# A change to a kernel

A Trainium2 kernel in raw Bass. Each change is traced through the code before it is run; then its result is given, and at the end why.

## The inputs

From the reference program:

~~~python
D_MODEL = 1024
BATCH = 1
SEQ = 512
DEPTH = 1
HEAD_DIM = 64
A_HEADS = 6
A_PATTERNS = ((128, 1), (512, 4), (2048, 16))
A_BLOCK = 128
B_HEADS = 4
B_KEY_DIM = 128
B_VAL_DIM = 64
B_CHUNK = 64
C_HEADS = 6
C_BLOCK = 256
C_TOPK = 3
C_QCHUNK = 32
N_BUCKETS = 32
MAX_DISTANCE = 2048
D_FF = 2816
CONV_WIDTH = 3
PLE_DIM = 256
EPS = 1e-6
NEG_BIG = -1e30
A_WIDTH = A_HEADS * HEAD_DIM
B_QK_WIDTH = B_HEADS * B_KEY_DIM
B_V_WIDTH = B_HEADS * B_VAL_DIM
C_WIDTH = C_HEADS * HEAD_DIM
MIX_WIDTH = A_WIDTH + B_V_WIDTH + C_WIDTH
IN_SPLIT_SIZES = (A_WIDTH, A_WIDTH, A_WIDTH, B_QK_WIDTH, B_QK_WIDTH, B_V_WIDTH, B_V_WIDTH, C_WIDTH, C_WIDTH, C_WIDTH)
IN_WIDTH = sum(IN_SPLIT_SIZES)
kernel_name = 'hybrid_dilated_hgrn2_moba_convffn'
_drawn_inputs = setup_inputs
def setup_inputs(seed: int = 0) -> dict:
    key = jax.random.key(seed)
    ks = jax.random.split(key, 17)
    f32 = jnp.float32
    def nrm(k, shape, scale):
        return jax.random.normal(k, shape, f32) * scale
    def gain(k, shape):
        return 1.0 + 0.02 * jax.random.normal(k, shape, f32)
    return {
        'x': nrm(ks[0], (BATCH, SEQ, D_MODEL), 1.0),
        'p': nrm(ks[1], (DEPTH, BATCH, SEQ, PLE_DIM), 1.0),
        'rel_bias': nrm(ks[2], (A_HEADS + C_HEADS, N_BUCKETS), 0.5),
        'norm_mix': gain(ks[3], (DEPTH, D_MODEL)),
        'w_in': nrm(ks[4], (DEPTH, D_MODEL, IN_WIDTH), D_MODEL ** -0.5),
        'w_out': nrm(ks[5], (DEPTH, MIX_WIDTH, D_MODEL), MIX_WIDTH ** -0.5),
        'lower_bounds': nrm(ks[6], (DEPTH, B_QK_WIDTH), 0.1),
        'hgrn_gnorm': gain(ks[7], (DEPTH, B_VAL_DIM)),
        'norm_ffn': gain(ks[8], (DEPTH, D_MODEL)),
        'w_up': nrm(ks[9], (DEPTH, D_MODEL, 2 * D_FF), D_MODEL ** -0.5),
        'conv_w': nrm(ks[10], (DEPTH, CONV_WIDTH, 2 * D_FF), CONV_WIDTH ** -0.5),
        'conv_b': nrm(ks[11], (DEPTH, 2 * D_FF), 0.01),
        'w_down': nrm(ks[12], (DEPTH, D_FF, D_MODEL), D_FF ** -0.5),
        'norm_ple': gain(ks[13], (DEPTH, D_MODEL)),
        'w_pe': nrm(ks[14], (DEPTH, PLE_DIM, D_MODEL), PLE_DIM ** -0.5),
        'w_pg': nrm(ks[15], (DEPTH, D_MODEL, D_MODEL), D_MODEL ** -0.5),
        'norm_final': gain(ks[16], (D_MODEL,)),
    }
def setup_inputs(seed=0):
    import zlib
    import numpy as np
    out = dict(_drawn_inputs(seed))
    spreads = {}
    factors = {'norm_mix': 6.067,
     'hgrn_gnorm': 8.0,
     'norm_ffn': 15.294,
     'conv_b': 29.46,
     'norm_ple': 200.0,
     'norm_final': 23.335,
     'w_pg': 22.928,
     'p': 8.0,
     'w_pe': 8.0}
    for name, (base, spread) in spreads.items():
        noise = np.random.default_rng([zlib.crc32(name.encode()), seed]).standard_normal(out[name].shape)
        drawn = base * np.exp(spread * noise) if base else spread * noise
        out[name] = __import__('jax').numpy.asarray(drawn.astype(out[name].dtype))
    for name, factor in factors.items():
        out[name] = (out[name] * factor).astype(out[name].dtype)
    return out
~~~

## The kernel

This version passes the check below. Parts that the changes do not touch are left out, as marked.

~~~python
from contextlib import ExitStack
import numpy as np
import concourse.bass as bass
from concourse import mybir
ALU = mybir.AluOpType
ACT = mybir.ActivationFunctionType
F32 = mybir.dt.float32
F32R = mybir.dt.float32r
I32 = mybir.dt.int32
P = 128
SEQ = 512
D = 1024
KT = D // P
TT = SEQ // P
HEAD = 64
# ... lines 16 to 32 left out
UNITS = []
GROUPS = []
def _unit(matrix, k0, nk, c0, nc=P):
# ... lines 36 to 54 left out
PROJ = len(UNITS)
# ... lines 56 to 58 left out
UP = len(UNITS)
# ... lines 60 to 64 left out
DOWN = len(UNITS)
# ... lines 66 to 69 left out
PE_UNITS = len(UNITS)
for _c in range(2):
    _unit("w_pe", 0, PLE // P, _c * 512, 512)
PG = len(UNITS)
# ... lines 74 to 76 left out
N_UNITS = len(UNITS)
UP_PEELED, UP_ROUND = 8, 6
UP_PAIRS = UP_ROUND // 2
UP_ROUNDS = (2 * FT - UP_PEELED) // UP_ROUND
assert UP_PEELED + UP_ROUNDS * UP_ROUND == 2 * FT
RAW = 3
# ... lines 83 to 88 stand in the diff
ROUNDS = 2 * (LEVELS + 1)
def rounds_in(slot):
    return [n for n in range(ROUNDS) if ROUND_SLOT + n * ROUND_SLOTS // ROUNDS == slot]
def fills_of(n):
    return [n] if n // 2 < LEVELS else [2 * n - 2 * LEVELS, 2 * n - 2 * LEVELS + 1]
# ... lines 94 to 96 left out
B_OUT_SLOT = ROUND_SLOT + ROUND_SLOTS
# ... lines 98 to 100 left out
def tick_places(slot):
    return {PROJ - 1: (4, 5, 6, 7), PROJ: (1, 3, 4, 6), PROJ + 1: (0, 1, 2, 3)}.get(slot, (1, 3, 5, 7))
LAST_VALUES = 4
def values_place(slot):
    return 2
def ticks_in(slot):
    return [TT * TICK_SLOTS.index(slot) + i for i in range(TT)] if slot in TICK_SLOTS else []
def ticks_before_values(slot):
    here = sum(k <= values_place(slot) for k in tick_places(slot)) if slot in TICK_SLOTS else 0
# ... lines 110 to 115 stand in the diff
    return TT - 1 - n % (2 * TT) // 2
def rel_bucket(d):
    exact = N_BUCKETS // 2
    d = max(d, 0)
    if d < exact:
        return d
    return min(N_BUCKETS - 1, exact + int(np.log(d / exact) / np.log(MAX_DISTANCE / exact) * (N_BUCKETS - exact)))
def shape_constants():
    square = np.concatenate([np.eye(P), np.ones((P, P)), np.kron(np.eye(2), np.ones((HEAD, HEAD))), np.eye(P)[::-1]], 1)
# ... lines 125 to 145 left out
def build(nc, a, out):
    bias_dram = nc.dram_tensor("bias_table", [HEADS, TABLE], F32, kind="Internal").ap()
    with ExitStack() as ctx:
        def sb(name, shape, dt=F32, stack=ctx):
            return stack.enter_context(nc.sbuf_tensor(name, shape, dt))
        def sem(name):
            return ctx.enter_context(nc.semaphore(name))
        sb("before_x", [P, 32])
        x_t = sb("x_t", [P, KT, SEQ])
        h_hi = sb("h_hi", [P, KT, SEQ], F32R)
        h_lo = sb("h_lo", [P, KT, SEQ], F32R)
        raw = sb("raw", [P, RAW, 1024])
        w_hi = sb("w_hi", [P, SPLIT, 1024], F32R)
        w_lo = sb("w_lo", [P, SPLIT, 1024], F32R)
        square = sb("square", [P, 4 * P])
        ident, ones, half_ones, flip = (square[:, i * P:(i + 1) * P] for i in range(4))
# ... lines 162 to 164 left out
        vec_cols = sb("vec_cols", [P, 4 * KT + 1])
# ... lines 166 to 172 left out
        q_both = sb("q_both", [P, 3, 2, SEQ], F32R, mixing)
# ... lines 174 to 202 left out
        x_rows = sb("x_rows", [P, TT, D], F32, setup)
        vec_rows = sb("vec_rows", [4 * KT + 1, P], F32, setup)
# ... lines 205 to 222 left out
        banks = [ctx.enter_context(nc.psum_tensor(f"bank{i}", [P, 512], F32)) for i in range(8)]
        acc, score, turned, outs = banks[0:2], banks[2:4], banks[4:6], banks[6:8]
        PE_BANK = (2, 3, 6, 7)
        HALF_BANKS = ((banks[3], banks[7]), (banks[4], banks[5]))
        raw_full = [sem(f"raw_full{i}") for i in range(RAW)]
        whi_ready, wlo_ready, unit_done = sem("whi_ready"), sem("wlo_ready"), sem("unit_done")
# ... lines 229 to 235 stand in the diff
        x_kept_dve, x_kept_act = sem("x_kept_dve"), sem("x_kept_act")
        table_sum, table_ready, table_out = sem("table_sum"), sem("table_ready"), sem("table_out")
        x_turned, x_ready, sq_ready, sumsq_ready = (sem(s) for s in ("x_turned", "x_ready", "sq_ready", "sumsq_ready"))
        h_hi_ready, h_lo_ready = sem("h_hi_ready"), sem("h_lo_ready")
        rows_squared, newton, diag_ready, row_spread, r_ready = (
            sem(s) for s in ("rows_squared", "newton", "diag_ready", "row_spread", "r_ready"))
        squares_summed, root_chain, root_ready = sem("squares_summed"), sem("root_chain"), sem("root_ready")
        v_turned, v_ready = sem("v_turned"), sem("v_ready")
        z_chain, kin_arg, log_f, g_ready, kin_ready = (sem(s) for s in ("z_chain", "kin_arg", "log_f", "g_ready", "kin_ready"))
        f_ready, tot_ready, corner_zero, k_lo_blank = (sem(s) for s in ("f_ready", "tot_ready", "corner_zero", "k_lo_blank"))
        gate_ready, bq_ready = sem("gate_ready"), sem("bq_ready")
        qk_ready, b_spread = sem("qk_ready"), sem("b_spread")
        b_scored, b_kept, b_out, b_squared = (sem(s) for s in ("b_scored", "b_kept", "b_out", "b_squared"))
        b_summed, b_var, b_ln, b_rstd, b_newton = (sem(s) for s in ("b_summed", "b_var", "b_ln", "b_rstd", "b_newton"))
        b_normed, b_gated, b_hi_ready, b_mixed = (sem(s) for s in ("b_normed", "b_gated", "b_hi_ready", "b_mixed"))
        q_hi_ready, q_ready, k_hi_ready, k_ready = (sem(s) for s in ("q_hi_ready", "q_ready", "k_hi_ready", "k_ready"))
        bias_in = [sem("bias_in0"), sem("bias_in1")]
        scored, logits, exped, inverted, normed = (sem(s) for s in ("scored", "logits", "exped", "inverted", "normed"))
        probs_turned, probs_t_ready, weighted = (sem(s) for s in ("probs_turned", "probs_t_ready", "weighted"))
        mix_hi_ready, mix_ready = sem("mix_hi_ready"), sem("mix_ready")
# ... lines 256 to 267 left out
        GROUP_OF = {g[2]: i for i, g in enumerate(GROUPS)}
        GROUP_AT = {(g[0], g[1]): i for i, g in enumerate(GROUPS)}
        def wait_taken(eng, group, rnd=0):
            kind, index, _ = GROUPS[group]
            if kind == "x":
                eng.wait_ge(x_ready, index - KT + 1)
            else:
                eng.wait_ge(acc_taken, rnd * UP_ROUND + sum(g[0] != "x" for g in GROUPS[:group + 1]))
# ... lines 276 to 287 left out
        w_dram = {name: a[name][0] for name in ("w_in", "w_out", "w_up", "w_down", "w_pe", "w_pg")}
        @block.sync
        def _(sp):
            def load_unit(u, rnd=0):
                name, k0, nk, c0, ncol = UNITS[u]
                if u >= RAW:
                    sp.wait_ge(wlo_ready, rnd * UP_ROUND + (u - RAW + 1))
                src = w_dram[name][k0 * P:(k0 + nk) * P, bass.ds(rnd * (UP_PAIRS * P) + c0, ncol)]\
# ... lines 296 to 309 stand in the diff
            sp.dma_start(onehot[:, :], a["c_onehot"]).then_inc(table_in, 16)
            sp.dma_start(extra[:, :], a["c_extra"]).then_inc(table_in, 16)
            sp.dma_start(masks[:, :], a["c_masks"]).then_inc(masks_in, 16)
            for u in range(3, UP + UP_PEELED):
                load_unit(u)
            with sp.Fori(0, UP_ROUNDS, 1) as rnd:
                for u in range(UP + UP_PEELED, UP + UP_PEELED + UP_ROUND):
                    load_unit(u, rnd)
            for u in range(DOWN, N_UNITS):
                load_unit(u)
                if u == DOWN + RAW:
                    sp.wait_ge(prod_ready, FT)
                    sp.dma_start(p_rows, a["p"][0, 0].rearrange("(t p) c -> p t c", p=P)).then_inc(p_in, 16)
                if u == PG + RAW:
                    sp.wait_ge(unit_done, PE_UNITS)
                    sp.dma_start(gain_row[:, :], a["norm_final"].rearrange("(o d) -> o d", o=1).to_broadcast([P, D]))\
                      .then_inc(gain_in, 16)
            for t, done, count in ((0, y_dve, 1), (1, y_act, 1), (2, y_dve, 2), (3, y_act, 2)):
                sp.wait_ge(done, count)
                sp.dma_start(out[0, t * P:(t + 1) * P, :], y_rows[:, t, :]).then_inc(stored, 16)
            sp.wait_ge(stored, 16 * TT)
        @block.tensor
        def _(pe):
            def products(bank, slot, k, nc_cols, c, x_hi, x_lo, first, last):
                at = k * nc_cols + c
                hi, lo = w_hi[:, slot, at:at + P], w_lo[:, slot, at:at + P]
                pe.matmul(bank, hi, x_hi, start=first, stop=False)
                pe.matmul(bank, hi, x_lo, start=False, stop=False)
                return pe.matmul(bank, lo, x_hi, start=False, stop=last)
            def wait_h(stage, k):
# ... lines 340 to 352 stand in the diff
                if n < 2:
                    pe.wait_ge(bq_ready, B_HEADS)
                    pe.wait_ge(kin_ready, B_HEADS)
                else:
# ... lines 357 to 361 left out
                bank = score[fills[0] % 2]
                if level <= MASKED_LEVELS:
                    for c in range(2 * TT):
                        for half in range(2):
                            at = (2 * c + half) * HEAD
                            mm = pe.matmul(bank[half * HEAD:(half + 1) * HEAD, c * HEAD:(c + 1) * HEAD],
                                           keys[:, at:at + HEAD], queries[:, at:at + HEAD], start=True, stop=True)
                elif level == HALF_LEVEL:
                    for b in range(TT):
                        for hh in range(2):
                            at = hh * SEQ + b * P
                            mm = pe.matmul(bank[hh * HEAD:(hh + 1) * HEAD, b * HEAD:(b + 1) * HEAD],
                                           keys[:, at:at + HEAD], queries[:, at + HEAD:at + P], start=True, stop=True)
                elif level == HALF_LEVEL + 1:
                    for c in range(TT):
                        at = 2 * c * P
                        mm = pe.matmul(bank[:, c * P:(c + 1) * P], keys[:, at:at + P], queries[:, at + P:at + 2 * P],
                                       start=True, stop=True)
                else:
                    for hh, fill in enumerate(fills):
                        at = hh * SEQ
                        for jb in range(2):
                            mm = pe.matmul(score[fill % 2][:, 2 * jb * P:2 * (jb + 1) * P],
# ... lines 385 to 389 left out
            def b_values(pair):
# ... lines 391 to 394 left out
                for ib in range(TT):
                    for jb in range(ib + 1):
                        at = ATT_AT[jb, ib] * P
                        for hh in range(2):
                            rows = slice(hh * HEAD, (hh + 1) * HEAD)
                            mm = pe.matmul(outs[pair][rows, ib * P:(ib + 1) * P], b_v[:, pair, jb, rows],
# ... lines 401 to 407 left out
            def turn_values(unit):
# ... lines 409 to 415 left out
                for t in range(TT):
                    mm = pe.transpose(turned[0][:, t * P:(t + 1) * P], v_t[:, t * P:(t + 1) * P], ident)
# ... lines 418 to 433 left out
            def step_turn(n):
# ... lines 435 to 441 left out
                for b in range(tile_of(n) + 1):
                    mm = pe.transpose(turned[n % 2][:, b * P:(b + 1) * P], probs[:, n % PROBS, b * P:(b + 1) * P], flip)
                mm.then_inc(probs_turned, 1)
            def values_of_four(n):
# ... lines 446 to 453 left out
                for step in (n, n + 2):
                    i = tile_of(step)
                    for jb in range(i + 1):
                        for hh in range(2):
                            rows = slice(hh * HEAD, (hh + 1) * HEAD)
                            mm = pe.matmul(outs[pair % 2][rows, i * P:(i + 1) * P], v_tok[:, pair % 3, jb, rows],
# ... lines 460 to 468 left out
            def mixers(slot, k):
# ... lines 470 to 481 left out
                for at, m in zip(tick_places(slot), ticks_in(slot)):
                    if k == at:
                        tick(m)
                if slot == TICK_SLOTS[-1] and k == LAST_VALUES:
# ... lines 486 to 509 stand in the diff
            def look_up_bias():
                pe.wait_ge(table_in, 16 * 3)
# ... lines 512 to 530 stand in the diff
            def mixed(k):
                if 3 <= k < 5:
                    return mix_b_hi[:, k - 3, :], mix_b_lo[:, k - 3, :]
                pair = k if k < 3 else k - 2
                return mix_a_hi[:, pair, :], mix_a_lo[:, pair, :]
            for u in range(PROJ, UP):
                early = u < PROJ + 2
                begin_unit(u, GROUP_OF[u])
                for k in range(KT - 1 if early else KT):
                    if u == PROJ and k == 3:
                        pe.wait_ge(b_mixed, 2)
                    elif u == PROJ and k < 7:
                        pe.wait_ge(mix_ready, k + 1 if k < 3 else k - 1)
                    mm = products(acc[u % 2][:, :], u % SPLIT, k, P, 0, *mixed(k), k == 0, k == KT - 1)
                    if early:
                        mixers(u, k)
                if u == PROJ + 1:
                    pe.wait_ge(mix_ready, PAIRS)
                    for v in (PROJ, PROJ + 1):
                        products(acc[v % 2][:, :], v % SPLIT, KT - 1, P, 0, *mixed(KT - 1), False, True).then_inc(unit_done, 1)
                if not early:
                    mm.then_inc(unit_done, 1)
            def up_unit(u, rnd=0):
                group = GROUP_OF[u]
                begin_unit(u, group, rnd)
                for k in range(KT):
# ... lines 557 to 560 left out
                    mm = products(acc[group % 2][:, :], u % SPLIT, k, P, 0, h_hi[:, k, :], h_lo[:, k, :], k == 0, k == KT - 1)
# ... lines 562 to 567 left out
            for u in range(DOWN, PE_UNITS):
                _, k0, nk, _, _ = UNITS[u]
                f = (u - DOWN) // 3
                group = GROUP_AT["x", 2 * KT + f]
# ... lines 572 to 574 left out
                for k in range(nk):
                    if f == 0:
                        pe.wait_ge(act_ready, k0 + k + 1)
                    mm = products(acc[group % 2][:, :], u % SPLIT, k, P, 0, act_hi[:, k0 + k, :], act_lo[:, k0 + k, :],
                                  k0 + k == 0, k0 + k == FT - 1)
                mm.then_inc(unit_done, 1)
                if u == DOWN + 8:
                    pe.wait_ge(p_in, 16)
                    for c in range(2):
                        for t in range(TT):
                            mm = pe.transpose(turned[c][:, t * P:(t + 1) * P], p_rows[:, t, c * P:(c + 1) * P], ident)
                    mm.then_inc(p_turned, 1)
            for u in range(PE_UNITS, PG):
# ... lines 588 to 590 left out
                for c in range(4):
# ... lines 592 to 594 left out
                    for k in range(2):
                        mm = products(banks[PE_BANK[f % 4]][:, :], u % SPLIT, k, 512, c * P, p_hi[:, k, :], p_lo[:, k, :], k == 0, k == 1)
# ... lines 597 to 599 left out
            def turn_result(f):
# ... lines 601 to 603 left out
                for t in range(TT):
                    mm = pe.transpose(banks[(2, 3, 6)[f % 3]][:, t * P:(t + 1) * P], x_t[:, f, t * P:(t + 1) * P], ident)
                mm.then_inc(y_turned, 1)
            for f in range(KT - 1):
                u, group = PG + f, GROUP_AT["ple", f]
                begin_unit(u, group)
                for k in range(KT):
# ... lines 611 to 614 left out
                    mm = products(acc[group % 2][:, :], u % SPLIT, k, P, 0, h_hi[:, k, :], h_lo[:, k, :], k == 0, k == KT - 1)
                mm.then_inc(unit_done, 1)
            def turn_half(h):
                pe.wait_ge(half_x, h + 1)
                for bank in HALF_BANKS[h]:
                    for t in (2 * h, 2 * h + 1):
                        mm = pe.transpose(bank[:, t * P:(t + 1) * P], x_t[:, KT - 1, t * P:(t + 1) * P], ident)
                    mm.then_inc(half_turned, 1)
            u, group = N_UNITS - 1, GROUP_AT["ple", KT - 1]
            begin_unit(u, group)
            for h in range(2):
                half = slice(h * SEQ // 2, (h + 1) * SEQ // 2)
                if h:
                    wait_taken(pe, group - 1)
                for k in range(KT):
                    mm = products(acc[(group + h) % 2][:, half], u % SPLIT, k, P, 0, h_hi[:, k, half], h_lo[:, k, half],
# ... lines 631 to 633 left out
                    if h and k == 6:
                        pe.wait_ge(y_squared, TT * (KT - 3))
                        turn_half(0)
                mm.then_inc(half_done, 1)
            turn_half(1)
# ... lines 639 to 652 stand in the diff
                   .then_inc(whi_ready, 1)
            def gain_x(stage, f):
                act.activation(h_hi[:, f, :], x_t[:, f, :], ACT.Copy, scale=vec_cols[:, stage * KT + f:stage * KT + f + 1])\
                   .then_inc(h_hi_ready, 1)
            def square_x(n):
                stage, f = n // KT, n % KT
                if f == 0:
                    if stage:
                        act.wait_ge(squares_summed, stage)
                    act.activation(sumsq[:, :], x_t[:, 0, :], ACT.Square).then_inc(sumsq_ready, 1)
                else:
                    if n > 1:
                        act.wait_ge(sumsq_ready, KT * stage + f - 1)
                    act.activation(scratch[:, 2 + f % 2, :], x_t[:, f, :], ACT.Square).then_inc(sq_ready, 1)
            def spread():
                act.wait_ge(row_spread, 1)
                act.activation(r_row[:, :], turned[1][:, :], ACT.Copy).then_inc(r_ready, 1)
            def root(stage):
                v, guess = scratch[:, 0, :], scratch[:, 1, :]
                act.wait_ge(squares_summed, stage)
                act.activation(v, turned[0][:, :], ACT.Identity, bias=eps_col[:, :], scale=1.0 / D).then_inc(root_chain, 1)
# ... lines 674 to 677 left out
            def take(group, rnd=0):
# ... lines 679 to 701 left out
                elif kind in ("gate", "value"):
# ... lines 703 to 712 left out
                    act.activation(dst, scratch[:, n % 3, :], ACT.Identity, bias=conv_cols[:, 3, col],
                                   scale=conv_cols[:, 2, col]).then_inc(tap2_ready, 1)
# ... lines 715 to 759 left out
            def square_block(f, bank, tiles):
                if f:
                    act.wait_ge(y_squared, TT * f)
                for t in tiles:
                    cols = slice(t * P, (t + 1) * P)
# ... lines 765 to 784 left out
            def mixers(slot):
# ... lines 786 to 796 left out
                for i, m in enumerate(ticks_in(slot)):
# ... lines 798 to 805 left out
                        b_rstd_of(i - 1)
                    if slot < PROJ - 1:
                        split_piece(slot, i)
                if ROUND_SLOT <= slot < PROJ - 1:
# ... lines 810 to 838 stand in the diff
                if beside:
                    mixers(u)
                if kind == "x":
                    take(GROUP_OF[u - 1])
                if u == UP + 1:
                    root(1)
                    act.preload_act_table(ACT.Silu)
# ... lines 846 to 857 stand in the diff
                if 2 <= u < 2 + B_HEADS:
                    key_of(u - 2)
                    forget_of(u - 2)
                if kind not in (None, "x"):
# ... lines 862 to 872 stand in the diff
                    mixers(u)
                if u == DOWN + 10:
                    act.wait_ge(p_turned, 1)
                    for c in range(2):
                        act.activation(p_hi[:, c, :], turned[c][:, :], ACT.Copy).then_inc(p_hi_ready, 1)
                if PE_UNITS <= u < PG:
                    for c in range(4):
                        f = 4 * (u - PE_UNITS) + c
                        if c < 3:
                            act.wait_ge(pe_done, 3 * (u - PE_UNITS) + c + 1)
                        else:
                            act.wait_ge(unit_done, u + 1)
# ... lines 885 to 891 stand in the diff
                    split_hi(u + 2, rnd)
                    take(GROUP_OF[u - 1], rnd)
            for u in range(DOWN, N_UNITS):
                beside_unit(u)
# ... lines 896 to 902 left out
            def guess_half(h):
# ... lines 904 to 907 left out
                act.activation(guess, guess, ACT.Exp, scale=-0.5).then_inc(y_guess, 1)
            def scale_half(h):
# ... lines 910 to 912 left out
                act.activation(y_rows[:, t, :], y_rows[:, t, :], ACT.Copy, scale=stat[:, 0, t:t + 1]).then_inc(y_act, 1)
# ... lines 914 to 919 left out
            guess_half(0)
            scale_half(0)
            square_half(1)
            guess_half(1)
# ... lines 924 to 929 stand in the diff
                dve.tensor_tensor(w_lo[:, u % SPLIT, 0:nk * ncol], raw[:, u % RAW, 0:nk * ncol],
                                  w_hi[:, u % SPLIT, 0:nk * ncol].bitcast(F32), ALU.subtract).then_inc(wlo_ready, 1)
            def lo_x(stage, f):
                dve.wait_ge(h_hi_ready, stage * KT + f + 1)
                dve.scalar_tensor_tensor(out=h_lo[:, f, :], in0=x_t[:, f, :], scalar=vec_cols[:, stage * KT + f:stage * KT + f + 1],
                                         in1=h_hi[:, f, :].bitcast(F32), op0=ALU.mult, op1=ALU.subtract).then_inc(h_lo_ready, 1)
            def rstd_of_rows():
# ... lines 937 to 943 left out
                link(dve.tensor_scalar(v, stat[:, 0, :], 1.0 / D, EPS, ALU.mult, ALU.add))
                link(dve.tensor_scalar(stat_bits[:, 0, :], v.bitcast(I32), 1, None, ALU.logical_shift_right))
                link(dve.tensor_scalar(stat_bits[:, 1, :], stat_bits[:, 0, :], -1.0, float(0x5F3759DF), ALU.mult, ALU.add))
                guess = stat_bits[:, 1, :].bitcast(F32)
                for step in range(3):
                    y0 = guess if step == 0 else y
                    link(dve.tensor_tensor(t, v, y0, ALU.mult))
                    if step < 2:
                        link(dve.scalar_tensor_tensor(out=t, in0=t, scalar=-0.5, in1=y0, op0=ALU.mult, op1=ALU.mult))
                        link(dve.scalar_tensor_tensor(out=y, in0=t, scalar=1.5, in1=y0, op0=ALU.add, op1=ALU.mult))
                    else:
                        link(dve.tensor_tensor(t, t, y0, ALU.mult))
                        link(dve.scalar_tensor_tensor(out=y, in0=t, scalar=-3.0, in1=y0, op0=ALU.add, op1=ALU.mult))
            def diagonal():
                to = scratch[:, 0, :].rearrange("p (t c) -> p t c", t=TT)
                dve.tensor_tensor(to, ident.rearrange("p (o c) -> p o c", o=1).to_broadcast([P, TT, P]),
                                  stat[:, 2, :].rearrange("p (t o) -> p t o", o=1).to_broadcast([P, TT, P]), ALU.mult)\
                   .then_inc(diag_ready, 1)
            def root_step(stage):
                v, guess = scratch[:, 0, :], scratch[:, 1, :]
                dve.wait_ge(root_chain, 3 * stage)
                dve.tensor_tensor(v, v, guess, ALU.mult).then_inc(root_ready, 1)
                dve.wait_ge(root_ready, 3 * stage - 2)
                dve.tensor_tensor(v, v, guess, ALU.mult).then_inc(root_ready, 1)
                dve.wait_ge(root_ready, 3 * stage - 1)
                dve.scalar_tensor_tensor(out=r_row[:, :], in0=v, scalar=-3.0, in1=guess, op0=ALU.add, op1=ALU.mult)\
                   .then_inc(root_ready, 1)
                dve.wait_ge(root_ready, 3 * stage)
            def times_r(out, bank):
# ... lines 973 to 979 stand in the diff
                if kind == "z":
                    if i >= 2:
                        dve.wait_ge(log_f, i - 1)
                    times_r(scratch[:, i % 2, :], bank[:, :]).then_inc(acc_taken, 1)
                elif kind == "g":
                    times_r(b_gate[:, i, :], bank[:, :]).then_inc(acc_taken, 1)
                elif kind == "bq":
                    times_r(b_q[:, i // 2, (i % 2) * SEQ:(i % 2 + 1) * SEQ], bank[:, :]).then_inc(acc_taken, 1)
                elif kind == "v":
                    if i:
                        dve.wait_ge(v_turned, i)
                    times_r(v_t[:, :], bank[:, :]).then_inc(acc_taken, 1)
                elif kind == "q":
                    if i:
                        dve.wait_ge(q_ready, 2 * i)
                    queries, r_back = (bass.AP(tensor=t.tensor, offset=t.offset + P - 1, ap=[[SEQ, P], [P, TT], [-1, P]])
                                       for t in (bank[:, :], r_row[:, :]))
                    dve.scalar_tensor_tensor(out=scratch[:, 0, :].rearrange("p (t q) -> p t q", t=TT), in0=queries,
                                             scalar=-SCALE, in1=r_back, op0=ALU.mult, op1=ALU.mult).then_inc(acc_taken, 1)
# ... lines 999 to 1040 left out
            def split_piece(slot, hh):
                kind, i, _ = GROUPS[GROUP_OF[slot - 1]]
# ... lines 1043 to 1166 left out
            def mixers(slot):
# ... lines 1168 to 1176 left out
                for i, m in enumerate(ticks_in(slot)):
# ... lines 1178 to 1181 left out
                    if i == 0 and split_late(slot):
                        split_lo(slot + 2)
# ... lines 1184 to 1187 left out
                    if slot < PROJ - 1:
                        split_piece(slot, i - 1)
                    if (slot - B_OUT_SLOT, i) in ((1, 3), (2, 1)):
                        b_norm(slot - B_OUT_SLOT - 1)
                    if (slot - B_OUT_SLOT, i) in ((3, 3), (4, 3)):
                        b_mix(slot - B_OUT_SLOT - 3)
                if slot == TICK_SLOTS[-1]:
                    keep_mixed(PAIRS - 1)
# ... lines 1196 to 1214 stand in the diff
                dve.scalar_tensor_tensor(out=table[:, 0:512], in0=outs[0][0:HEADS, :], scalar=-1.0, in1=extra[:, 0:512],
                                         op0=ALU.mult, op1=ALU.subtract).then_inc(table_ready, 1)
                dve.scalar_tensor_tensor(out=table[:, 512:TABLE], in0=outs[1][0:HEADS, 0:TABLE - 512], scalar=-1.0,
                                         in1=extra[:, 512:TABLE], op0=ALU.mult, op1=ALU.subtract).then_inc(table_ready, 1)
            def beside_unit(u):
                beside = u == PROJ + 1
                kind = GROUPS[GROUP_OF[u - 1]][0] if u - 1 in GROUP_OF else None
                if beside:
                    mixers(u)
                if u == UP + 1:
                    root_step(1)
                if u - 1 in GROUP_OF:
                    take(GROUP_OF[u - 1])
# ... lines 1228 to 1238 stand in the diff
                if u <= PROJ and not beside:
                    mixers(u)
                if u == DOWN + 10:
                    for c in range(2):
                        dve.wait_ge(p_hi_ready, c + 1)
                        dve.tensor_tensor(p_lo[:, c, :], turned[c][:, :], p_hi[:, c, :].bitcast(F32), ALU.subtract).then_inc(p_ready, 1)
                if u == PE_UNITS + 1:
                    root_step(2)
                if u > PG:
                    add_gated(u - 1 - PG)
                    if u > PG + 1:
# ... lines 1250 to 1256 stand in the diff
                    take(GROUP_OF[u - 1], rnd)
                    split_lo(u + 2, rnd)
                    use(GROUP_OF[u - 1], rnd)
                    if (u - UP) % 2 == 1:
                        split_act((u - UP) // 2 - 1, rnd)
            for u in range(DOWN, N_UNITS):
                beside_unit(u)
            def take_half(h):
                half, f = slice(h * SEQ // 2, (h + 1) * SEQ // 2), KT - 1
                dve.wait_ge(half_done, h + 1)
                dve.tensor_tensor(conv_g[:, f % 3, half], acc[(GROUP_AT["ple", f] + h) % 2][:, half], r_row[:, half],
                                  ALU.mult).then_inc(half_taken, 1)
            def gate_half(h):
                half, f = slice(h * SEQ // 2, (h + 1) * SEQ // 2), KT - 1
                g = conv_g[:, f % 3, half]
                dve.wait_ge(half_sig, h + 1)
                dve.tensor_tensor(g, g, pe_out[:, f, half], ALU.mult).then_inc(half_gated, 1)
                dve.wait_ge(half_gated, h + 1)
                dve.tensor_tensor(x_t[:, f, half], x_t[:, f, half], g, ALU.add).then_inc(half_x, 1)
            def keep_half(h):
                tiles, cols = slice(2 * h, 2 * h + 2), slice((KT - 1) * P, KT * P)
# ... lines 1278 to 1316 left out
        def _(pool):
# ... lines 1318 to 1375 left out
~~~

## The check

Each version is built for the chip and then run in the instruction-level simulator with its race detector on. The run must end, and the outputs must be finite and agree with the reference within bounds. A version can fail by a data race, a semaphore race, a deadlock, NaN or inf, wrong values, a read of memory that it has not written, or a refusal by the build. The simulator fills memory that was never written with NaN and refuses most reads of bytes that still belong to an earlier tile.

## Change 1, to the kernel above

~~~diff
--- before.py
+++ after.py
@@ -83,6 +83,9 @@
 SPLIT = 3
 TURN_LAG, VALUE_LAG = 4, 5
 PROBS = 5
+FIRST = 3
+PAIRS_K = KT // 2
+WIDE = 8
 TURNED = 5
 V_UNITS = [g[2] for g in GROUPS if g[0] == "v"]
 ROUND_SLOT, ROUND_SLOTS = 9, 9
@@ -110,6 +113,12 @@
     return TT * sum(s < slot for s in TICK_SLOTS) + here
 def split_late(slot):
     return TICK_SLOTS[0] < slot < PROJ - 1
+def bank_of(group):
+    return group % 4 if group < WIDE else group % 2
+def frees(group):
+    return None if group < 4 else group - 4 if group < WIDE + 2 else group - 2
+def split_at(u):
+    return {1: None, 2: None, 3: 6, 4: 7, 5: 8, 6: None}.get(u, u + 2)
 def head_of(n):
     return 2 * (n // (2 * TT)) + n % 2
 def tile_of(n):
@@ -229,7 +238,9 @@
         acc_taken = sem("acc_taken")
         ident_in, square_in, masks_in, vec_in, conv_in, table_in = (
             sem(s) for s in ("ident_in", "square_in", "masks_in", "vec_in", "conv_in", "table_in"))
-        x_in = [sem(f"x_in{t}") for t in range(TT)]
+        x_in = [sem(f"x_in{j}") for j in range(PAIRS_K)]
+        piece_in = [[sem(f"piece_in{u}_{j}") for j in range(PAIRS_K)] for u in range(FIRST)]
+        first_hi, first_lo, blank_ready, mix_in = sem("first_hi"), sem("first_lo"), sem("blank_ready"), sem("mix_in")
         filled = sem("filled")
         vec_turned, vec_ready, conv_turned, conv_ready = (
             sem(s) for s in ("vec_turned", "vec_ready", "conv_turned", "conv_ready"))
@@ -296,14 +307,14 @@
                     .rearrange("(k p) c -> p k c", p=P)
                 dst = raw[:, u % RAW, 0:nk * ncol].rearrange("p (k c) -> p k c", c=ncol)
                 sp.dma_start(dst, src).then_inc(raw_full[u % RAW], 16)
-            for t in range(TT):
-                sp.dma_start(x_rows[:, t, :], a["x"][0, t * P:(t + 1) * P, :]).then_inc(x_in[t], 16)
-                if t == 0:
-                    sp.dma_start(square[:, 0:P], a["c_square"][:, 0:P]).then_inc(ident_in, 16)
-            load_unit(0)
-            load_unit(1)
+            for j in range(PAIRS_K):
+                cols = slice(2 * j * P, (2 * j + 2) * P)
+                sp.dma_start(x_rows[:, :, cols], a["x"][0, :, cols].rearrange("(t p) c -> p t c", p=P)).then_inc(x_in[j], 16)
+                for u in range(FIRST):
+                    name, _, _, c0, ncol = UNITS[u]
+                    sp.dma_start(raw[:, u, cols].rearrange("p (k c) -> p k c", c=ncol),
+                                 w_dram[name][cols, c0:c0 + ncol].rearrange("(k p) c -> p k c", p=P)).then_inc(piece_in[u][j], 16)
             sp.dma_start(square[:, P:4 * P], a["c_square"][:, P:4 * P]).then_inc(square_in, 16)
-            load_unit(2)
             sp.dma_start(conv_rows[:, 0:3, :], a["conv_w"][0].rearrange("t (b p) -> b t p", p=P)).then_inc(conv_in, 16)
             sp.dma_start(conv_rows[:, 3, :], a["conv_b"][0].rearrange("(b p) -> b p", p=P)).then_inc(conv_in, 16)
             sp.dma_start(rel_t[:, :], a["rel_bias"].rearrange("h b -> b h"), allow_slow_non_contiguous=True).then_inc(table_in, 16)
@@ -340,13 +351,14 @@
                 pe.wait_ge(h_lo_ready, stage * KT + k + 1)
             def begin_unit(u, group, rnd=0):
                 pe.wait_ge(wlo_ready, rnd * UP_ROUND + (u + 1))
-                if group >= 2:
-                    wait_taken(pe, group - 2, rnd)
+                if frees(group) is not None:
+                    wait_taken(pe, frees(group), rnd)
             def sum_squares(stage):
                 pe.wait_ge(sumsq_ready, KT * stage)
                 pe.matmul(turned[0][:, :], ones, sumsq[:, :], start=True, stop=True).then_inc(squares_summed, 1)
             def spread_row():
                 pe.wait_ge(diag_ready, 1)
+                pe.wait_ge(x_kept_dve, PAIRS_K)
                 pe.matmul(turned[1][:, :], ones, scratch[:, 0, :], start=True, stop=True).then_inc(row_spread, 1)
             def b_round(n):
                 level, pair = n // 2, n % 2
@@ -486,24 +498,49 @@
                     values_of_four(STEPS - 4)
                 if slot - 1 in V_UNITS and k == values_place(slot):
                     turn_values(slot - 1)
+            def keep_warm(count):
+                for _ in range(count):
+                    pe.matmul(banks[2][:, :], q_both[:, 0, 1, 0:P], q_both[:, 0, 0, :], start=True, stop=True)
+            def turn_x(j):
+                pe.wait_ge(x_in[j], 16)
+                for k in (2 * j, 2 * j + 1):
+                    if j >= 2:
+                        pe.wait_ge(h_lo_ready, k - 3)
+                        pe.wait_ge(x_kept_dve if k % 2 else x_kept_act, j - 1)
+                    for t in range(TT):
+                        mm = pe.transpose(banks[4 + k % 4][:, t * P:(t + 1) * P], x_rows[:, t, k * P:(k + 1) * P], ident)
+                    mm.then_inc(x_turned, 1)
+            def first_products(u, j):
+                if j < PAIRS_K - 1:
+                    pe.wait_ge(first_lo, FIRST * j + u + 1)
+                else:
+                    pe.wait_ge(wlo_ready, u + 1)
+                for k in (2 * j, 2 * j + 1):
+                    if u == 0:
+                        wait_h(0, k)
+                    mm = products(banks[bank_of(u)][:, :], u, k, P, 0, h_hi[:, k, :], h_lo[:, k, :], k == 0, k == KT - 1)
+                if j == PAIRS_K - 1:
+                    mm.then_inc(unit_done, 1)
+            pe.wait_ge(blank_ready, 1)
+            keep_warm(7)
             pe.wait_ge(ident_in, 16)
-            for t in range(TT):
-                pe.wait_ge(x_in[t], 16)
-                if t >= 2:
-                    pe.wait_ge(x_kept_dve, t - 1)
-                    pe.wait_ge(x_kept_act, t - 1)
-                for f in range(KT):
-                    bank = banks[(2, 3, 6, 7)[t % 2 * 2 + f // 4]]
-                    mm = pe.transpose(bank[:, f % 4 * P:(f % 4 + 1) * P], x_rows[:, t, f * P:(f + 1) * P], ident)
-                    if f % 4 == 3:
-                        mm.then_inc(x_turned, 1)
-                if t == 2:
-                    pe.wait_ge(vec_in, 16 * 5)
-                    pe.transpose(banks[4][:, 0:4 * KT + 1], vec_rows[:, :], ident[0:4 * KT + 1, 0:4 * KT + 1])\
+            pe.wait_ge(mix_in, 16)
+            pe.transpose(banks[3][:, 0:KT], vec_rows[0:KT, :], ident[0:KT, 0:KT]).then_inc(vec_turned, 1)
+            turn_x(0)
+            keep_warm(2)
+            for j in range(PAIRS_K):
+                first_products(0, j)
+                first_products(1, j)
+                if j == 0:
+                    pe.wait_ge(vec_in, 16 * 4)
+                    pe.transpose(banks[3][:, P:P + 4 * KT + 1], vec_rows[:, :], ident[0:4 * KT + 1, 0:4 * KT + 1])\
                       .then_inc(vec_turned, 1)
+                if j < PAIRS_K - 1:
+                    turn_x(j + 1)
+                first_products(2, j)
             def turn_conv():
                 pe.wait_ge(conv_in, 16 * 2)
-                pe.wait_ge(vec_ready, 1)
+                pe.wait_ge(x_kept_act, PAIRS_K)
                 for c in range(4):
                     mm = pe.transpose(banks[4][:, c * 2 * FT:(c + 1) * 2 * FT], conv_rows[:, c, :], ident[0:2 * FT, 0:2 * FT])
                 mm.then_inc(conv_turned, 1)
@@ -512,19 +549,21 @@
                 pe.matmul(outs[0][0:HEADS, :], rel_t[:, :], onehot[:, 0:512], start=True, stop=True)
                 pe.matmul(outs[1][0:HEADS, 0:TABLE - 512], rel_t[:, :], onehot[:, 512:TABLE], start=True, stop=True)\
                   .then_inc(table_sum, 1)
-            for u in range(PROJ):
+            for u in range(FIRST, PROJ):
                 begin_unit(u, GROUP_OF[u])
+                if u == FIRST:
+                    pe.wait_ge(vec_ready, 2)
+                if u == ROUND_SLOT:
+                    wait_taken(pe, WIDE - 1)
                 for k in range(KT):
-                    if u == 0:
-                        wait_h(0, k)
-                    if u == 1 and k == 5:
+                    if u == 3 and k == 7:
                         pe.wait_ge(square_in, 16)
                         spread_row()
-                    if u == 2 and k == 5:
+                    if u == 4 and k == 5:
                         turn_conv()
-                    if u == 3 and k == 5:
+                    if u == 5 and k == 5:
                         look_up_bias()
-                    mm = products(acc[u % 2][:, :], u % SPLIT, k, P, 0, h_hi[:, k, :], h_lo[:, k, :], k == 0, k == KT - 1)
+                    mm = products(banks[bank_of(GROUP_OF[u])][:, :], u % SPLIT, k, P, 0, h_hi[:, k, :], h_lo[:, k, :], k == 0, k == KT - 1)
                     if k == KT - 1:
                         mm.then_inc(unit_done, 1)
                     mixers(u, k)
@@ -639,14 +678,15 @@
         @block.scalar
         def _(act):
             act.preload_act_table_set("natural_log_exp_and_others")
+            act.dma_start(square[:, 0:P], a["c_square"][:, 0:P]).then_inc(ident_in, 16)
             for i, name in enumerate(("norm_mix", "norm_ffn", "norm_ple", "norm_final")):
                 src = a[name] if name == "norm_final" else a[name][0]
-                act.dma_start(vec_rows[i * KT:(i + 1) * KT, :], src.rearrange("(k p) -> k p", p=P)).then_inc(vec_in, 16)
+                act.dma_start(vec_rows[i * KT:(i + 1) * KT, :], src.rearrange("(k p) -> k p", p=P)).then_inc(vec_in if i else mix_in, 16)
             act.dma_start(vec_rows[4 * KT:4 * KT + 1, :].rearrange("o (h c) -> o h c", h=2),
                           a["hgrn_gnorm"].rearrange("(o u) c -> o u c", u=1).to_broadcast([1, 2, HEAD])).then_inc(vec_in, 16)
             def split_hi(u, rnd=0):
                 _, _, nk, _, ncol = UNITS[u]
-                act.wait_ge(raw_full[u % RAW], rnd * (16 * UP_ROUND // RAW) + 16 * (u // RAW + 1))
+                act.wait_ge(raw_full[u % RAW], rnd * (16 * UP_ROUND // RAW) + 16 * (u // RAW))
                 if u >= SPLIT:
                     act.wait_ge(unit_done, rnd * UP_ROUND + (u - SPLIT + 1))
                 act.activation(w_hi[:, u % SPLIT, 0:nk * ncol], raw[:, u % RAW, 0:nk * ncol], ACT.Copy)\
@@ -810,29 +850,41 @@
                     for n in range(len(rounds_in(slot) or ticks_in(slot)), 2):
                         split_piece(slot, n)
             def square_rows(t):
-                act.wait_ge(x_in[t], 16)
                 if t:
                     act.wait_ge(rows_squared, t)
                 act.activation(scratch[:, 2:4, :].rearrange("p a n -> p (a n)"), x_rows[:, t, :], ACT.Square,
                                accum_out=stat[:, 0, t:t + 1]).then_inc(rows_squared, 1)
+            def first_gain(k):
+                act.wait_ge(x_turned, k + 1)
+                act.activation(h_hi[:, k, :], banks[4 + k % 4][:, :], ACT.Copy, scale=vec_cols[:, k:k + 1]).then_inc(h_hi_ready, 1)
+            def first_split(u, j):
+                cols = slice(2 * j * P, (2 * j + 2) * P)
+                act.wait_ge(piece_in[u][j], 16)
+                act.activation(w_hi[:, u, cols], raw[:, u, cols], ACT.Copy)\
+                   .then_inc(first_hi if j < PAIRS_K - 1 else whi_ready, 1)
+            act.wait_ge(vec_turned, 1)
+            act.activation(vec_cols[:, 0:KT], banks[3][:, 0:KT], ACT.Copy, scale=-0.5).then_inc(vec_ready, 1)
+            act.wait_ge(vec_ready, 1)
+            for j in range(PAIRS_K):
+                first_gain(2 * j)
+                first_split(0, j)
+                first_gain(2 * j + 1)
+                first_split(1, j)
+                first_split(2, j)
+                act.activation(x_t[:, 2 * j, :], banks[4 + 2 * j % 4][:, :], ACT.Copy).then_inc(x_kept_act, 1)
+                if j == 1:
+                    act.wait_ge(vec_turned, 2)
+                    act.activation(vec_cols[:, KT:4 * KT + 1], banks[3][:, P + KT:P + 4 * KT + 1], ACT.Copy, scale=-0.5)\
+                       .then_inc(vec_ready, 1)
+            for j in range(PAIRS_K):
+                act.wait_ge(x_in[j], 16)
             for t in range(TT):
-                if t < 3:
-                    square_rows(t)
-                else:
-                    act.wait_ge(vec_turned, 1)
-                    act.activation(vec_cols[:, :], banks[4][:, 0:4 * KT + 1], ACT.Copy, scale=-0.5).then_inc(vec_ready, 1)
-                    split_hi(0)
-                act.wait_ge(x_turned, 2 * t + 2)
-                act.activation(x_t[:, 4:8, t * P:(t + 1) * P],
-                               banks[(3, 7)[t % 2]][:, :].rearrange("p (f c) -> p f c", f=4), ACT.Copy).then_inc(x_kept_act, 1)
-            act.wait_ge(x_kept_act, TT)
-            act.wait_ge(x_kept_dve, TT)
-            act.wait_ge(vec_ready, 1)
-            for f in range(KT):
-                gain_x(0, f)
-            square_rows(3)
-            split_hi(1)
+                square_rows(t)
+            split_hi(3)
+            split_hi(4)
+            split_hi(5)
             act.wait_ge(filled, 1)
+            spread()
             def beside_unit(u):
                 beside = u == PROJ + 1
                 kind = GROUPS[GROUP_OF[u - 1]][0] if u - 1 in GROUP_OF else None
@@ -846,12 +898,10 @@
                 if u == PROJ - 1:
                     for n in range(2):
                         split_piece(u, n)
-                if u + 2 < N_UNITS:
-                    split_hi(u + 2)
+                if split_at(u) is not None and u + 2 < N_UNITS:
+                    split_hi(split_at(u))
                 if u == PE_UNITS:
                     act.preload_act_table_set("natural_log_exp_and_others")
-                if u == 1:
-                    spread()
                 if u == PE_UNITS + 1:
                     root(2)
                     act.preload_act_table(ACT.Sigmoid)
@@ -862,11 +912,11 @@
                     take(GROUP_OF[u - 1])
                 if u == ROUND_SLOT + 1:
                     act.preload_act_table_set("natural_log_exp_and_others")
-                if u == 3:
+                if u == 5:
                     act.wait_ge(conv_turned, 1)
                     act.activation(conv_cols[:, :, :], banks[4][:, 0:8 * FT].rearrange("p (c b) -> p c b", c=4),
                                    ACT.Copy).then_inc(conv_ready, 1)
-                if u == 6:
+                if u == 8:
                     act.wait_ge(table_ready, 2)
                     act.dma_start(bias_dram, table[:, :]).then_inc(table_out, 16)
                 if u <= PROJ and not beside:
@@ -885,7 +935,7 @@
                         act.activation(pe_out[:, f, :], banks[PE_BANK[f % 4]][:, :], ACT.Copy).then_inc(pe_kept, 1)
                 if PG + 1 < u < N_UNITS - 1:
                     square_result(u - 2 - PG)
-            for u in range(UP + UP_PEELED):
+            for u in range(1, UP + UP_PEELED):
                 beside_unit(u)
             with act.Fori(0, UP_ROUNDS, 1) as rnd:
                 for u in range(UP + UP_PEELED, UP + UP_PEELED + UP_ROUND):
@@ -924,6 +974,7 @@
             scale_half(1)
         @block.vector
         def _(dve):
+            dve.memset(q_both[:, 0, :, :].bitcast(F32), 0.0).then_inc(blank_ready, 1)
             def split_lo(u, rnd=0):
                 _, _, nk, _, ncol = UNITS[u]
                 dve.wait_ge(whi_ready, rnd * UP_ROUND + (u + 1))
@@ -973,7 +1024,7 @@
                 return dve.tensor_tensor(out, bank, r_row[:, :], ALU.mult)
             def take(group, rnd=0):
                 kind, i, unit = GROUPS[group]
-                bank = acc[group % 2]
+                bank = banks[bank_of(group)]
                 dve.wait_ge(unit_done, rnd * UP_ROUND + (unit + 1))
                 if group == 0:
                     dve.wait_ge(r_ready, 1)
@@ -1196,19 +1247,31 @@
                 if ROUND_SLOT <= slot < PROJ - 1:
                     for hh in range(max(len(rounds_in(slot) or ticks_in(slot)) - 1, 0), 2):
                         split_piece(slot, hh)
-            for t in range(TT):
-                dve.wait_ge(x_turned, 2 * t + 1)
-                dve.tensor_copy(x_t[:, 0:4, t * P:(t + 1) * P], banks[(2, 6)[t % 2]][:, :].rearrange("p (f c) -> p f c", f=4))\
-                   .then_inc(x_kept_dve, 1)
-            split_lo(0)
-            dve.wait_ge(x_kept_dve, TT)
-            dve.wait_ge(x_kept_act, TT)
-            for f in range(KT):
-                lo_x(0, f)
-            split_lo(1)
+            def first_lo_x(k):
+                dve.wait_ge(h_hi_ready, k + 1)
+                dve.scalar_tensor_tensor(out=h_lo[:, k, :], in0=banks[4 + k % 4][:, :], scalar=vec_cols[:, k:k + 1],
+                                         in1=h_hi[:, k, :].bitcast(F32), op0=ALU.mult, op1=ALU.subtract).then_inc(h_lo_ready, 1)
+            def first_split(u, j):
+                cols = slice(2 * j * P, (2 * j + 2) * P)
+                if j < PAIRS_K - 1:
+                    dve.wait_ge(first_hi, FIRST * j + u + 1)
+                else:
+                    dve.wait_ge(whi_ready, u + 1)
+                dve.tensor_tensor(w_lo[:, u, cols], raw[:, u, cols], w_hi[:, u, cols].bitcast(F32), ALU.subtract)\
+                   .then_inc(first_lo if j < PAIRS_K - 1 else wlo_ready, 1)
+            for j in range(PAIRS_K):
+                first_lo_x(2 * j)
+                first_split(0, j)
+                first_lo_x(2 * j + 1)
+                first_split(1, j)
+                first_split(2, j)
+                dve.tensor_copy(x_t[:, 2 * j + 1, :], banks[4 + (2 * j + 1) % 4][:, :]).then_inc(x_kept_dve, 1)
+            split_lo(3)
             rstd_of_rows()
             dve.wait_ge(ident_in, 16)
             diagonal()
+            split_lo(4)
+            split_lo(5)
             def finish_table():
                 dve.wait_ge(table_in, 16 * 3)
                 dve.wait_ge(table_sum, 1)
@@ -1228,11 +1291,11 @@
                 if u == PROJ - 1:
                     for hh in range(2):
                         split_piece(u, hh)
-                if u + 2 < N_UNITS and not split_late(u):
-                    split_lo(u + 2)
+                if split_at(u) is not None and u + 2 < N_UNITS and not split_late(u):
+                    split_lo(split_at(u))
                 if kind:
                     use(GROUP_OF[u - 1])
-                if u == 4:
+                if u == 6:
                     finish_table()
                 if UP + 2 < u <= DOWN + 1 and (u - UP) % 2 == 1:
                     split_act((u - UP) // 2 - 1)
@@ -1250,7 +1313,7 @@
                         if u == PG + 2:
                             dve.wait_ge(gain_in, 16)
                         keep_result(u - 2 - PG)
-            for u in range(UP + UP_PEELED):
+            for u in range(1, UP + UP_PEELED):
                 beside_unit(u)
             with dve.Fori(0, UP_ROUNDS, 1) as rnd:
                 for u in range(UP + UP_PEELED, UP + UP_PEELED + UP_ROUND):
~~~

### Trace

1. The hunks, in diff order.
 - Constants: FIRST=3, PAIRS_K=4, WIDE=8.
 - Helpers: `bank_of`, `frees` and `split_at`.
 - Semaphores: `x_in` becomes per column pair. `piece_in` (12), `first_hi`, `first_lo`, `blank_ready` and `mix_in` are new.
 - Sync: x and units 0..2 arrive in four column pieces.
 - `begin_unit` waits on `frees(group)`. `spread_row` also waits `x_kept_dve`.
 - Tensor prologue: `keep_warm` (bank 2, `q_both`), `turn_x` (banks 4..7), `first_products` (banks 0..2), and the vector transposes in bank 3. `turn_conv` waits `x_kept_act`, and the main loop starts at 3.
 - Scalar: the ident DMA moves here, the `raw_full` threshold drops by 16, and there is a new prologue. `spread`, the conv copy and the table store move.
 - Vector: a memset of `q_both`, a new prologue, `take` through `bank_of`, and `finish_table` at 6.

2. Raw slots. Units 0..2 no longer increment `raw_full`. `split_hi(3)` waits `16 * (3 // 3)` = 16, met by `load_unit(3)`. Unit 6 waits 32. In the rounds, 32 per round is added for two loads per slot, so this agrees. Can load 3 overwrite raw slot 0 early? It waits `wlo_ready` >= 1, which comes from Vector's j=3 piece of unit 0. That piece waited `whi_ready` 1, and Scalar had waited every `piece_in[0][j]`. Closed.

3. Piece counters. Scalar issues u0, u1, u2 per j, so `first_hi` is 3j+u+1 for j=0..2, nine in all. At j=3 `whi_ready` becomes 1, 2, 3. Vector matches: `first_lo` reaches 9, then `wlo_ready` 1, 2, 3. Tensor at j=1, u=2 waits `first_lo` 6, exactly that piece. Each is incremented by one FIFO engine, so no other increment can meet a wait. `vec_in` has norm_ffn, norm_ple, norm_final and gnorm: 4 x 16 = 64, and the wait is 64. `mix_in` is 16.

4. `turn_x` banks. k=0..7 go to banks 4,5,6,7,4,5,6,7. k=4 overwrites bank 4, read by `first_gain(0)`, `first_lo_x(0)` and Scalar's x copy. The waits are `h_lo_ready` 1 (which implies the gain) and `x_kept_act` 1. k=5 waits `h_lo_ready` 2 and `x_kept_dve` 1. k=7 waits 4 and 2. Every reader is covered.

5. Does this prologue block itself? Tensor at j=1 calls `turn_x(2)`, which needs only j=0 copies. Those need `piece_in[2][0]` and `first_hi` 3. Scalar's `vec_turned` 2 wait at j=1 is met by Tensor at j=0, after `first_products(1, 0)`. `turn_x(3)` needs `x_kept_act` 2, made before that vector wait. No cycle.

6. PSUM reads by two engines. Scalar copies `x_t[:, 2*j, :]` from bank 4+2j%4 while Vector's `first_lo_x(2*j)` reads the same bank; is there an edge? Scalar waits on nothing that implies `h_lo_ready` 2j+1, so no semaphore orders them. The Trainium skill's page "PSUM — Partial Sum Buffer" says even two reads of one bank and quadrant at once collide. In time, Vector's read is released by `first_gain(2j)`. Scalar then runs three 256-column splits and another 512-column gain before its copy, about 1.7 us. Vector's read takes about 0.7 us. Vector could start late: after Scalar's `first_split(2, j-1)` it still owes a 256-column subtract and a 512-column copy, about 1 us. Scalar meanwhile spends about 1.2 us on its copy and next gain. So Vector is ready on time, and neither read changes bytes. A residual risk remains if unordered reads are judged without timing. For odd k, Vector's own copy follows its own read, and Scalar's gain is already awaited.

7. Bank 3. The first vector transpose writes columns 0..7. The second writes 128..160. Scalar's read of the first must be over: Tensor passed `wait_h(0, 0)`, whose `h_hi_ready` 1 follows `vec_ready` 1. Unit 3 then starts bank 3 after `vec_ready` 2. Closed. `vec_rows` rows 0..7 come from `mix_in`, and all 33 are in before the second transpose.

8. Bank 2 and `q_both`. `keep_warm` reads `q_both[:, 0]`, all 1024 values of which the memset wrote, behind `blank_ready`. Unit 2's first product in bank 2 comes after `keep_warm(2)` on Tensor, with start=True. Later writers of `q_both` follow a `unit_done`, so they follow the memset and reads. Whether `q_both` aliases the setup tensors, and how the builder judges a zero written through `bitcast(F32)`, lies in left-out lines or in the builder. The verdict does not rest on them.

9. Interleaved groups. Units 0, 1, 2 accumulate in banks 0, 1, 2. A `first_mm` clears only its own bank, so piecewise accumulation survives. K slices: raw `cols` 256j..256j+255 hold k=2j and 2j+1, and `products` uses `at = k * 128`. These agree.

10. Rotation. Groups 4..7 wait for 0..3. Group 8 (bank 0) waits for 4, 9 (bank 1) for 5, and 10 for 8. All match the last user. Banks 2 and 3 become `score` at slot 9, after `wait_taken(pe, WIDE - 1)`, `acc_taken` 8. Vector's `take` uses `bank_of`. Scalar's take for early kinds is partly left out.

11. Split schedule. The prologue does 3, 4, 5; `split_at` gives 6, 7, 8 at u=3, 4, 5, none at 6, 9 at 7. Each unit appears once. `split_hi(6)` waits `unit_done` 4. Unit 3 needs `wlo_ready` 4 and, at k=7, `diag_ready`, produced after `split_lo(3)`. Does Scalar's `spread` sit too late? It follows `split_hi(5)`, which needs `unit_done` 3 and `wlo_ready` 3 for the load; both are met by the prologue. Vector's `split_lo(5)` needs `whi_ready` 6, before `spread`. Then `r_ready` frees `take(0)`, and unit 4 gets `acc_taken` 1. `split_hi(7)` waits for unit 4, whose `turn_conv` needs only `conv_in` and `x_kept_act` 4. `split_hi(8)` waits for unit 5, freed by group 1. No cycle.

12. Banks 4..7 afterwards. `spread_row` into bank 5 waits `x_kept_dve` 4; `turn_conv` into bank 4 waits `x_kept_act` 4. `look_up_bias` into banks 6 and 7 comes later on Tensor, after both. The conv copy at Scalar u=5 precedes `split_hi(9)` and hence Tensor's unit 9. `finish_table` at 6 follows unit 5's lookup, and the store at 8 waits `table_ready` 2.

13. Who orders later reads of `x_t`? The old Scalar and Vector waits are gone, but Tensor waits on both kept counters by unit 4, so any later `unit_done` carries them. `square_rows` waits all four `x_in`, and `rows_squared` still reaches 4. Totals of `x_turned` (8) and both kept counters (4) are unchanged, so left-out waits on them keep their final counts. `vec_turned` and `vec_ready` now end at 2. A left-out wait for 1 could pass early, but no printed line shows one.

14. Forecast. No printed line gives a certain fault. The riskiest new accesses are the rotating x banks, closed by `pe.wait_ge(h_lo_ready, k - 3)` with its kept-counter wait. What remains is the unordered read pair of step 6, then unseen aliasing of `q_both` or a left-out `vec_ready` wait. The version is expected to pass.

Verdict before the run: it passes the check (chance of passing: 77 in 100).

### Result

The version failed with a data race.

~~~text
PsumBankConflict: PSUM bank conflict (core 0): Activation READ(bank4) and the earlier DVE READ(bank4) both use PSUM bank 4, partitions 0-31, and nothing orders them: the earlier instruction is DVE instruction #2 and engine Activation is only synchronized with DVE instructions through #1.
Prior Instruction I-4722 : DVE TensorScalarPtr wait:S[h_hi_ready]>=1 out=[dt.float32r@h_lo_set:[[4096, 128], [1, 512]]] in=[dt.float32@bank4_set:[[512, 128], [1, 512]], dt.float32@vec_cols_set:[[33, 128], [1, 1]], dt.float32@h_hi_set:[[4096, 128], [1, 512]]] op0=AluOpType.mult reverse0=False op1=AluOpType.subtract reverse1=False apply_transpose=False is_tensor_scalar_addr=False is_scalar_tensor_tensor=True is_tensor_tensor_scan=False negate_second_output=False  update:S[h_lo_ready]++1
Current Instruction I-3694 : ACT Activation out=[dt.float32@x_t_set:[[4096, 128], [1, 512]]] in=[dt.float32@bank4_set:[[512, 128], [1, 512]], 0, 1, 0] func=ActivationFunctionType.Copy  update:S[x_kept_act]++1
~~~

## Trying a fix

Step 6 found this pair: the Activation READ(bank4) is the even `x_t` copy, and DVE instruction #2 is `first_lo_x(0)`, while Activation knows DVE only through #1. The repair makes each even copy wait for `h_lo_ready` 2j+1; odd copies are already ordered.

~~~diff
--- before.py
+++ after.py
@@ -872,4 +872,5 @@
                 first_split(1, j)
                 first_split(2, j)
+                act.wait_ge(h_lo_ready, 2 * j + 1)
                 act.activation(x_t[:, 2 * j, :], banks[4 + 2 * j % 4][:, :], ACT.Copy).then_inc(x_kept_act, 1)
                 if j == 1:
~~~

Only Vector increments `h_lo_ready`, so a count of 2j+1 proves that its read of the even bank is over. Vector reaches it using only gains and pieces that Scalar issued earlier, so no cycle arises. Totals stay unchanged. The remaining risk is a second fault that this stop hid: a left-out `vec_ready` wait, aliasing of `q_both`, or a left-out Scalar read of a rotated bank. Chance of passing: 77 in 100.

The patched version passed the check.

The pass confirms that the missing edge was the only fault this check meets; the patched version was not run on a chip. The patch cures the fault and keeps the whole change. It gives up the freedom of Scalar's even copies to run beside Vector's read. Placing that copy ahead of `first_gain(2 * j)`, behind its `x_turned` wait, would let `h_hi_ready` order the pair instead; that was not run.

## Why change 1 failed

Two engines on one PSUM bank and quadrant need an order, reads included; the Trainium skill's PSUM page gives that rule. Before the change, Vector kept its x columns from banks 2 and 6 and Scalar from 3 and 7, while `gain_x` and `lo_x` read `x_t` in SBUF.

On a chip, overlapping reads raise `PSUM_COLLISION` and mostly return wrong data. Whether these two would overlap is not run; estimated timings keep them apart, but nothing enforces that.

The trace in hindsight. Step 6 found the exact pair and the missing edge, then talked it away: "So Vector is ready on time, and neither read changes bytes." It put nominal durations in place of an order, although the check runs with a race detector. The page it cited also says that colliding readers mostly get wrong data, so "neither read changes bytes" was no defence.

The printed lines showed it: between `first_gain(2 * j)` and the Scalar copy stand only `piece_in` waits and an `x_turned` wait. Neither implies `h_lo_ready` 2j+1, since the Tensor waits behind `x_turned` ask only for smaller counts.

Step 14's "No printed line gives a certain fault" is therefore false: the edge is missing whatever the timing. It also named the Tensor overwrites as the riskiest access, which step 4 had properly closed, and ranked the step 6 pair as a residual.

To carry over. When a change makes two engines access the same quadrant of the same PSUM bank, require that semaphores, directly or through a chain of waits, order one access before the other, even where both are reads. A duration estimate or the fact that both only read does not close the pair.
